# A change to a kernel

A Trainium2 kernel in raw Bass. Each change is traced through the code before it is run; then its result is given, and at the end why.

## The inputs

From the reference program:

~~~python
D_MODEL = 1024
BATCH = 1
SEQ = 1024
DEPTH = 1
LRU_WIDTH = D_MODEL
LRU_BLOCK_W = 256
LRU_BLOCKS = LRU_WIDTH // LRU_BLOCK_W
CONV_W = 4
LRU_C = 8.0
N_HEADS = 8
HEAD_DIM = D_MODEL // N_HEADS
ATTN_WIDTH = N_HEADS * HEAD_DIM
Q_BLOCK = 128
N_GROUPS = 4
EXPERTS_PER_GROUP = 8
N_EXPERTS = N_GROUPS * EXPERTS_PER_GROUP
TOP_K = 2
D_EXPERT = D_MODEL // 2
ROUTE_BLOCK = 128
EPS = 1e-6
IN_WIDTHS = (LRU_WIDTH, LRU_WIDTH, ATTN_WIDTH, ATTN_WIDTH, ATTN_WIDTH, N_HEADS, D_MODEL, D_MODEL)
IN_WIDTH = sum(IN_WIDTHS)
kernel_name = 'hybrid_rglru_fox_hmoe'
_drawn_inputs = setup_inputs
def setup_inputs(seed: int = 0) -> dict:
    key = jax.random.key(seed)
    ks = jax.random.split(key, 23)
    f32 = jnp.float32
    def nrm(k, shape, fan_in):
        return jax.random.normal(k, shape, f32) * (fan_in ** -0.5)
    u = jax.random.uniform(ks[9], (DEPTH, LRU_WIDTH), f32, minval=0.9, maxval=0.999)
    a0 = u ** (1.0 / LRU_C)
    return {
        'x': jax.random.normal(ks[0], (BATCH, SEQ, D_MODEL), f32),
        'g_mix': 1.0 + 0.05 * jax.random.normal(ks[1], (DEPTH, D_MODEL), f32),
        'w_in': nrm(ks[2], (DEPTH, D_MODEL, IN_WIDTH), D_MODEL),
        'conv_w': nrm(ks[3], (DEPTH, CONV_W, LRU_WIDTH), CONV_W),
        'conv_b': 0.02 * jax.random.normal(ks[4], (DEPTH, LRU_WIDTH), f32),
        'w_rg_a': nrm(ks[5], (DEPTH, LRU_BLOCKS, LRU_BLOCK_W, LRU_BLOCK_W), LRU_BLOCK_W),
        'b_rg_a': 0.02 * jax.random.normal(ks[6], (DEPTH, LRU_WIDTH), f32),
        'w_rg_x': nrm(ks[7], (DEPTH, LRU_BLOCKS, LRU_BLOCK_W, LRU_BLOCK_W), LRU_BLOCK_W),
        'b_rg_x': 0.02 * jax.random.normal(ks[8], (DEPTH, LRU_WIDTH), f32),
        'lru_lambda': jnp.log(a0) - jnp.log1p(-a0),
        'b_forget': 2.0 + 0.1 * jax.random.normal(ks[10], (DEPTH, N_HEADS), f32),
        'w_lru_out': nrm(ks[11], (DEPTH, LRU_WIDTH, D_MODEL), LRU_WIDTH),
        'w_attn_out': nrm(ks[12], (DEPTH, ATTN_WIDTH, D_MODEL), ATTN_WIDTH),
        'w_out': nrm(ks[13], (DEPTH, D_MODEL, D_MODEL), D_MODEL),
        'g_ffn': 1.0 + 0.05 * jax.random.normal(ks[14], (DEPTH, D_MODEL), f32),
        'w_route_group': nrm(ks[15], (DEPTH, D_MODEL, N_GROUPS), D_MODEL),
        'b_route_group': 0.01 * jax.random.normal(ks[16], (DEPTH, N_GROUPS), f32),
        'w_route_expert': nrm(ks[17], (DEPTH, D_MODEL, N_EXPERTS), D_MODEL),
        'b_route_expert': 0.01 * jax.random.normal(ks[18], (DEPTH, N_EXPERTS), f32),
        'w_exp_gate': nrm(ks[19], (DEPTH, N_EXPERTS, D_MODEL, D_EXPERT), D_MODEL),
        'w_exp_up': nrm(ks[20], (DEPTH, N_EXPERTS, D_MODEL, D_EXPERT), D_MODEL),
        'w_exp_down': nrm(ks[21], (DEPTH, N_EXPERTS, D_EXPERT, D_MODEL), D_EXPERT),
        'g_final': 1.0 + 0.05 * jax.random.normal(ks[22], (D_MODEL,), f32),
    }
def setup_inputs(seed=0):
    import zlib
    import numpy as np
    out = dict(_drawn_inputs(seed))
    spreads = {}
    factors = {'b_rg_a': 24.215,
     'b_rg_x': 7.984,
     'b_forget': 120.216,
     'b_route_group': 5.589,
     'b_route_expert': 3.73}
    for name, (base, spread) in spreads.items():
        noise = np.random.default_rng([zlib.crc32(name.encode()), seed]).standard_normal(out[name].shape)
        drawn = base * np.exp(spread * noise) if base else spread * noise
        out[name] = jnp.asarray(drawn.astype(out[name].dtype))
    for name, factor in factors.items():
        out[name] = (out[name] * factor).astype(out[name].dtype)
    return out
~~~

## The kernel

This version passes the check below. Parts that the changes do not touch are left out, as marked.

~~~python
from collections import namedtuple
import concourse.bass as bass
from concourse import mybir
F32 = mybir.dt.float32
F32R = mybir.dt.float32r
I32 = mybir.dt.int32
ALU = mybir.AluOpType
ACT = mybir.ActivationFunctionType
AX = mybir.AxisListType
P = 128
D = 1024
T = 1024
KD = D // P
NT = T // P
HALF = 512
# ... lines 16 to 23 left out
NE = NG * EG
FE = 512
# ... lines 26 to 31 left out
USED = ("A11", "S1", "S2", "A12", "S3", "S4", "A22")
# ... lines 33 to 39 left out
BLK = 96
MOST = -(-T // BLK)
MAXX = 2 * T // BLK + 2 * T // BLK % 2
RAW, SPLIT = 12, 3
RUN, DOWN_RUN = 2, 1
SLOTS = (NE + MAXX) * BLK
Programs = namedtuple("Programs", "sync gpsimd tensor scalar vector")
class Map:
    def __init__(self, nc, start, end):
        self.nc, self.at, self.end = nc, start, end
    def put(self, name, shape, dt=F32):
        size = 4
        for n in shape[1:]:
            size *= n
        place = self.nc.alloc_sbuf_tensor_at(name, shape, dt, offset=self.at)
        self.at += (size + 31) // 32 * 32
        assert self.at <= self.end, (name, self.at, self.end)
        return place
class Steps:
    def __init__(self, engine, sem, start=0):
        self.engine, self.sem, self.start, self.n = engine, sem, start, 0
    def did(self, instruction):
        instruction.then_inc(self.sem, 1)
        self.n += 1
        self.engine.wait_ge(self.sem, self.start + self.n)
class Kernel:
    def __init__(self, nc, ins, out):
# ... lines 67 to 69 left out
        dram = lambda name, shape, dt=F32: nc.dram_tensor(name, shape, dt).ap()
        self.qk_d = dram("qk_d", (NH, P, 4, T))
        self.v_d = dram("v_d", (NH // 2, 2, P, 2, NT, HD))
        self.sig_d = dram("sig_d", (2, KD, P, T))
        self.gelu_d = dram("gelu_d", (KD, P, T))
        self.bias_d = dram("bias_d", (NH, T))
# ... lines 76 to 84 stand in the diff
        fixed = Map(nc, low, high)
        self.ident = fixed.put("ident", [P, P])
        self.ones = fixed.put("ones", [P, P])
        self.zeros = fixed.put("zeros", [P, P])
# ... lines 89 to 92 left out
        self.wgt = fixed.put("wgt", [P, 2, NT])
        self.dest = fixed.put("dest", [P, 2, NT], I32)
# ... lines 95 to 97 left out
        low = fixed.at
# ... lines 99 to 101 left out
        self.act_start, self.high, self.fixed_end = mixer.at, high, fixed.at
# ... lines 103 to 105 left out
        self.work_start = mixer.at
# ... lines 107 to 125 left out
        self.ps = [nc.alloc_psum_tensor(f"ps{t}", [P, 2 * HALF], F32) for t in range(4)]
    def sem(self, name):
        self.stage_sems.append(self.nc.alloc_semaphore(name))
        return self.stage_sems[-1]
# ... lines 130 to 150 left out
    def product(self, pe, ps, s, c, chunks_in=None, by_half=False, order=range(KD), first_in=None):
        wh, wl = (w[s][:, :, c * P:(c + 1) * P] for w in (self.w_h, self.w_l))
        for half, n, k in ((half, n, k) for half in range(2 if by_half else 1) for n, k in enumerate(order)):
# ... lines 154 to 163 left out
    def product_rows(self, pe, ps, s, tile, uh, ul, ks=range(KD)):
        rows = slice(tile * P, (tile + 1) * P)
# ... lines 166 to 171 left out
        nc, k_ = self.nc, self
# ... lines 173 to 178 left out
        rstd = work.put("na_rstd", [P, NT])
        power = work.put("na_power", [P, NT])
        n_rows = (CONV_W + 6) * KD
        rows = work.put("na_rows", [n_rows, P])
# ... lines 183 to 186 left out
        squared, averaged, powered, scaled = (self.sem(f"na_{n}") for n in ("squared", "averaged", "powered", "scaled"))
        turned, high, low = self.sem("na_turned"), self.sem("na_high"), self.sem("na_low")
# ... lines 189 to 381 left out
        mm = self.product_rows(pe, self.value_ps(t), s, t, self.uh, self.ul)
# ... lines 383 to 416 left out
        nc, k_ = self.nc, self
# ... lines 418 to 425 left out
        fr, e, w1, dw, eq, before, c_sum = (
            work.put(f"d_{n}", [P, NH, NT]) for n in ("fr", "e", "w1", "dw", "eq", "before", "sum"))
# ... lines 428 to 572 left out
        nc, k_ = self.nc, self
# ... lines 574 to 577 left out
        stored, a_lo, mm = self.quad_stored, self.a_lo, self.half_mm
        copied, added, final, final_lo, t_low = (self.sem("wn_" + n) for n in ("copied", "added", "final", "final_lo", "t_low"))
# ... lines 580 to 594 left out
            def store(n, q):
                kind, i = HALVED[n]
                c, cols = q // 2, slice(q % 2 * HALF, (q % 2 + 1) * HALF)
                if n < NQK:
                    sp.wait_ge(final_lo, 4 * n + FINAL.index(q) + 1)
                    for part, st in enumerate((st_h, st_l)):
                        sp.dma_start(k_.qk_d[2 * i + c][:, 2 - 2 * "KQ".index(kind) + part, cols], quad(st, q).bitcast(F32))\
                            .then_inc(stored[q], 16)
                else:
                    sp.wait_ge(final, 4 * n + FINAL.index(q) + 1)
                    rows = k_.gelu_d if kind == "G" else k_.sig_d["LA".index(kind)]
                    sp.dma_start(rows[2 * i + c][:, cols], quad(st_l, q).bitcast(F32)).then_inc(stored[q], 16)
# ... lines 607 to 660 left out
            def finish(n, q):
                act.wait_ge(added, 7 * n + JOINED[q])
                result = quad(st_l, q).bitcast(F32)
                if n < NQK:
                    if n > 0:
                        act.wait_ge(stored[q], 16 * k_.quads_until(n))
                    act.activation(quad(st_h, q), result, ACT.Copy, scale=scale_of(n)).then_inc(final, 1)
                else:
                    act.activation(result, result, ACT.Gelu_apprx_tanh if HALVED[n][0] == "G" else ACT.Sigmoid).then_inc(final, 1)
# ... lines 670 to 737 left out
        nc, k_ = self.nc, self
# ... lines 739 to 755 left out
        sem = self.sem
# ... lines 757 to 761 left out
        t_done, a_done, root, mixed, own = (sem(f"lru_{n}") for n in ("t", "a", "root", "mixed", "own"))
        w_a, w_x = (self.ins[n][0].rearrange("b (c p) n -> b p c n", p=P) for n in ("w_rg_a", "w_rg_x"))
        zeroed, cleared, filled = sem("lru_zeroed"), sem("lru_cleared"), sem("lru_filled")
        zeros = self.zeros
# ... lines 766 to 1000 left out
        nc, k_ = self.nc, self
        n_pairs = D // WB // 2
        p0, self.pairs = self.pairs, self.pairs + n_pairs
        weights = self.ins["w_lru_out" if branch == 0 else "w_attn_out"][0]
# ... lines 1005 to 1165 left out
        nc, k_ = self.nc, self
# ... lines 1167 to 1179 left out
        sem = self.sem
        qk_in, v_in, bias_in, stored = k_.qk_in, k_.v_in, k_.bias_in, k_.o_stored
        names = ("mask", "masked", "s_mm", "least", "exped", "inverted", "t_mm", "hi", "lo", "pv_mm", "o_out")
        masks, masked, s_mm, least, exped, inverted, t_mm, hi, lo, pv_mm, o_out = (sem("at_" + n) for n in names)
        inv_stored, inv_in = ([sem(f"at_inv_{n}{g}") for g in range(2)] for n in ("stored", "in"))
# ... lines 1185 to 1216 left out
            def store(i, c, g):
                sp.wait_ge(o_out, 4 * i + 2 * c + 2 - g)
                sp.dma_start(k_.o_d[2 * i + c][:, g * HALF:(g + 1) * HALF], o_sb[g][:, :]).then_inc(stored[g], 16)
# ... lines 1220 to 1391 left out
    def project_first(self):
        nc, k_, ins = self.nc, self, self.ins
# ... lines 1394 to 1399 left out
        self.raw_end = mix_at
        high = Map(nc, self.work_start + 4 * KD * T, self.high)
        self.x2 = Map(nc, self.act_start, self.act_start + 4 * NT * D).put("x2", [P, NT, D])
        self.e_h = [high.put(f"e_h{r}", [P, 4, HALF], F32R) for r in range(SPLIT)]
# ... lines 1404 to 1412 stand in the diff
        q_l = Map(nc, q_at, mix_at).put("q_l", [P, 2, KD, WB], F32R)
        q_h = Map(nc, q_at + 2 * PIECE, mix_at).put("q_h", [P, 2, KD, WB], F32R)
        over_w = Map(nc, self.fixed_end, self.act_start)
        xn = [over_w.put(f"rt_xn{b}", [P, D]) for b in range(3)]
        xt, square, g_b = over_w.put("rt_xt", [P, KD, P]), over_w.put("rt_square", [P, D]), over_w.put("rt_g", [P, D])
        at_expert = [over_w.put(f"rt_ate{s}", [P, NT, NE]) for s in range(2)]
        at_rank = [over_w.put(f"rt_atr{s}", [P, NT, BLK]) for s in range(2)]
        put, sem = high.put, self.sem
# ... lines 1421 to 1423 left out
        zeros = put("rt_zeros", [BLK, NE + MAXX + 1], I32)
        total, mean, rstd, power = (put(f"rt_{n}", [P, NT]) for n in ("total", "mean", "rstd", "power"))
        i_grp, i_grp0, g_eq, grp = (put(f"rt_{n}", [P, 2, NG]) for n in ("igrp", "igrp0", "geq", "grp"))
        i_exp, i_exp0, eq, m_exp = (put(f"rt_{n}", [P, 2, NE]) for n in ("iexp", "iexp0", "eq", "mexp"))
# ... lines 1428 to 1434 stand in the diff
            put(f"rt_{n}", [P, NT]) for n in ("gmax", "m1", "m2", "gsum", "ex", "inv", "sel", "dst"))
        lists = Map(nc, mix_at + 3 * PIECE, self.work_start)
        rank_s = self.rank_s = lists.put("ls_rank", [P, NT + 1, NE])
        self.past, self.which = lists.put("ls_past", [P, NT, NE]), lists.put("ls_which", [1, NX])
# ... lines 1439 to 1441 left out
        self.before = Map(nc, lists.at, self.work_start).put("ls_before", [1, NX, NE])
        limit = self.limit = lists.put("ls_limit", [P, NE, MOST - 1])
        self.over = lists.put("ls_over", [P, NE, MOST - 1])
        weights = ins["w_out"][0]
# ... lines 1446 to 1454 left out
        const_in, zeroed, filled, consts, weighted = (sem("rt_" + n) for n in ("in", "zeroed", "filled", "consts", "weighted"))
        def sync(sp):
            sp.wait_ge(k_.w_used[1], p0)
            for t in range(NT):
                sp.dma_start(k_.x2[:, t, :], k_.x[t * P:(t + 1) * P, :]).then_inc(x_in[t], 16)
            rows = lambda w: w[0].rearrange("(k p) n -> p k n", p=P)
            sp.dma_start(b_r[:, 0:NG], ins["b_route_group"][0].partition_broadcast(P)).then_inc(const_in, 16)
            sp.dma_start(b_r[:, NG:NL], ins["b_route_expert"][0].partition_broadcast(P)).then_inc(const_in, 16)
            sp.dma_start(w_r[:, :, 0:NG], rows(ins["w_route_group"])).then_inc(const_in, 16)
            sp.dma_start(w_r[:, :, NG:NL], rows(ins["w_route_expert"])).then_inc(const_in, 16)
# ... lines 1465 to 1474 stand in the diff
            pool.memset(zeros[:, :], 0).then_inc(zeroed, 1)
# ... lines 1476 to 1544 left out
        def rest():
            rows_mm, rows_added = sem("pr_rows_mm"), sem("pr_rows_added")
            g_in, late_consts = sem("rt_g_in"), sem("rt_late")
            squared, averaged, powered, scaled = (sem("rt_" + n) for n in ("squared", "averaged", "powered", "scaled"))
            stored = [sem(f"rt_stored{b}") for b in range(3)]
            turned, copied, logit_mm, logit_out = (sem("rt_" + n) for n in ("turned", "copied", "logit", "logit_out"))
# ... lines 1551 to 1559 stand in the diff
                    sp.wait_ge(rows_added, t + 1)
                    sp.dma_start(k_.x2_d[t * P:(t + 1) * P, :], k_.x2[:, t, :]).then_inc(x2_stored, 16)
# ... lines 1562 to 1567 left out
            def gpsimd(pool):
                iota = lambda out, pattern, base, step, done: pool.iota(
                    out, pattern, base=base, channel_multiplier=step,
                    allow_small_or_imprecise_dtypes=True).then_inc(done, 1)
# ... lines 1572 to 1580 left out
                for j in range(2):
                    pool.indirect_dma_start(out=k_.xg[j][:, :], out_offset=None, in_=k_.xn_d,
                                            in_offset=bass.IndirectOffsetOnAxis(ap=k_.slots_i[0:BLK, j:j + 1], axis=0))\
                        .then_inc(k_.gathered[j], 16)
            def tensor(pe):
# ... lines 1586 to 1637 left out
                logit(NT - 1)
# ... lines 1639 to 1650 stand in the diff
                    act.wait_ge(logit_mm, t)
                    act.activation(xt[:, :, :], ps_t[:, :].rearrange("p (k t) -> p k t", t=P), ACT.Copy).then_inc(copied, 1)
                def store(t):
                    act.wait_ge(scaled, t + 1)
                    act.dma_start(k_.xn_d[t * P:(t + 1) * P, :], xn[t % 3][:, :]).then_inc(stored[t % 3], 16)
                for t in range(NT):
                    if t >= 1:
                        rows_turned(t - 1)
# ... lines 1659 to 1668 stand in the diff
                for m in range(SPLIT):
                    k_.piece_hi(act, (0, 0, m))
            def vector(dve):
                steps = Steps(dve, own)
                did = steps.did
                tt = lambda out, a, b, op: did(dve.tensor_tensor(out, a, b, op))
                over_last = lambda v, n: v.unsqueeze(2).to_broadcast([P, 2, n])
                dve.wait_ge(g_in, 16)
                def add_rows(t):
                    dve.wait_ge(rows_mm, t + 1)
                    part = k_.x2[:, t, HALF:D]
                    dve.tensor_tensor(part, part, half_ps(t), ALU.add).then_inc(rows_added, 1)
# ... lines 1681 to 1683 left out
                def normed(t):
# ... lines 1685 to 1697 left out
                def select(b):
                    to = batch(b)
# ... lines 1700 to 1730 left out
                def ranks(b):
                    to = batch(b)
# ... lines 1733 to 1759 left out
                did(dve.tensor_scalar(inv[:, :], ex[:, :], 1.0, None, ALU.add))
# ... lines 1761 to 1769 stand in the diff
        self.route = rest
# ... lines 1771 to 1778 left out
    def load_piece(self, eng, piece, kind, half, e, first=False):
        j, b, m = piece
        if not first:
            eng.wait_ge(self.e_used[m % SPLIT], 2 * j + m // SPLIT + 1 - RAW // SPLIT)
        run = DOWN_RUN if kind == "down" else RUN
        lanes = self.ins["w_exp_" + kind][0][e].rearrange("(k p r) n -> p k (r n)", p=P, r=run)
        n = lanes.shape[1] // 2
        slot, _ = self.raw_slot(piece)
# ... lines 1787 to 1789 left out
        slot, before = self.raw_slot(piece)
# ... lines 1791 to 1793 left out
        slot, before = self.raw_slot(piece)
# ... lines 1795 to 1801 left out
        slot, _ = self.raw_slot(piece)
# ... lines 1803 to 1805 left out
    def piece_done(self, eng, piece):
        j, b, m = piece
        eng.wait_ge(self.e_used[m % SPLIT], 2 * j + m // SPLIT + 1)
    def piece_products(self, pe, ps, rows_h, rows_l, piece, first_piece, last_piece):
        j, b, m = piece
        slot, _ = self.raw_slot(piece)
# ... lines 1812 to 1818 left out
    def down_products(self, pe, ps, ht_h, ht_l, piece, half):
        j, b, m = piece
        slot, _ = self.raw_slot(piece)
        pe.wait_ge(self.e_lo[m % SPLIT], 2 * j + m // SPLIT + 1)
        w_h, w_l = self.e_h[m % SPLIT], self.e_l[slot]
        for k in range(2):
            at = 2 * half + k
# ... lines 1826 to 1829 left out
    def experts(self):
        nc, k_ = self.nc, self
# ... lines 1832 to 1835 left out
        silu = work.put("e_silu", [BLK, FE])
        hid = work.put("e_hid", [BLK, FE])
        y_sb = [work.put(f"e_y{b}", [BLK, D]) for b in range(2)]
        assert work.at <= self.raw_end + 3 * 16 * HALF
        ht_h, ht_l, idx = self.ht_h, self.ht_l, self.e_idx
        cnt, extra, ends, shift = (Map(nc, self.list_end + 4 * NE * n, self.high).put(f"ls_{name}", [P, NE])
# ... lines 1842 to 1871 stand in the diff
        ps_g, ps_u, ps_y = k_.ps[1][0:BLK, 0:HALF], k_.ps[1][0:BLK, HALF:2 * HALF], k_.ps[3][0:BLK, :]
        ident = k_.ident[0:BLK, 0:BLK]
        n_over = MAXX
        def gather(pool, j, b, slots, t=None):
            if type(j) is not int or j >= 2:
                pool.wait_ge(x_mm, j - 1)
# ... lines 1878 to 1891 stand in the diff
            for k in range(KD):
                at = k % RUN * (KD // RUN) + k // RUN
                mm = pe.transpose(ps_x[:, k, :], xg[b][:, at * P:(at + 1) * P], ident)
# ... lines 1895 to 1901 left out
        def up(pe, j, b, half, piece):
            if half == 0:
                pe.wait_ge(hid_out, j)
# ... lines 1905 to 1917 left out
        def x_high(act, j, b, used):
# ... lines 1919 to 1921 left out
            act.activation(xt_h[b][:, :, :], ps_x, ACT.Copy).then_inc(x_hi, 1)
# ... lines 1923 to 1925 left out
        def act_silu(act, j, gate_piece):
# ... lines 1927 to 1939 stand in the diff
                k_.piece_done(act, last_down)
            act.activation(ht_h[:, :, :], ps_h, ACT.Copy).then_inc(h_hi, 1)
        def h_low(dve, j):
            dve.wait_ge(h_hi, j + 1)
            dve.tensor_tensor(ht_l[:, :, :], ps_h, ht_h[:, :, :].bitcast(F32), ALU.subtract).then_inc(h_lo, 1)
        def rows_out(act, j, b, down_piece):
            k_.piece_done(act, down_piece)
            act.wait_ge(y_stored[b], 16 * (j // 2))
            act.activation(y_sb[b][:, :], ps_y[:, :], ACT.Copy).then_inc(y_out, 1)
        def rows_store(act, j, b):
            act.wait_ge(y_out, j + 1)
            act.dma_start(k_.y_d[bass.ds(BLK * j, BLK), :], y_sb[b][:, :]).then_inc(y_stored[b], 16)
# ... lines 1952 to 1955 left out
        def beyond(engine, body, before=None, after=None):
# ... lines 1957 to 1969 left out
        def sync(sp):
            def body(j, b):
                for m, kind, half, e in k_.loads_of(j):
                    k_.load_piece(sp, (j, b, m), kind, half, e)
            for b in range(2):
                sp.wait_ge(gathered[b], 16)
# ... lines 1976 to 1983 stand in the diff
            body(NE - 2, 0)
# ... lines 1985 to 1990 left out
            sp.dma_start(g_b[:, :], k_.ins["g_final"].partition_broadcast(P)).then_inc(g_in, 16)
            for e in range(PLAIN):
                sp.wait_ge(normed, ENDING.index(e) + 1)
                sp.dma_start(k_.out[e * P:(e + 1) * P, :], far[e][:, :]).then_inc(out_stored, 16)
            def again(n):
                for t in range(NT):
                    sp.dma_start(k_.x2[:, t, :], k_.x2_d[t * P:(t + 1) * P, :]).then_inc(reloaded, 16)
                for t in range(NT):
                    sp.wait_ge(normed, len(ENDING) + t + 1)
                    sp.dma_start(k_.out[t * P:(t + 1) * P, :], far[t][:, :]).then_inc(again_stored, 16)
                sp.wait_ge(again_stored, 16 * NT)
            def all_out():
                sp.wait_ge(out_stored, 16 * PLAIN)
                sp.wait_ge(placed, 16 * (len(ENDING) - PLAIN))
# ... lines 2005 to 2016 stand in the diff
            for j in range(2, NE):
# ... lines 2018 to 2029 stand in the diff
            with pool.If(0 < n):
# ... lines 2031 to 2073 stand in the diff
        def tensor(pe):
            turn_x(pe, 0, 0)
# ... lines 2076 to 2106 left out
        def scalar(act):
# ... lines 2108 to 2147 left out
            def squares(e, done):
                rows, scratch, _, lanes = rows_of(e)
                act.activation(scratch, rows, ACT.Square, scale=ROOT, accum_out=mean[0:lanes, e:e + 1]).then_inc(squared, 1)
                act.wait_ge(squared, done)
                act.activation(rstd[0:lanes, e:e + 1], mean[0:lanes, e:e + 1], ACT.Sqrt, bias=small[0:lanes, :]).then_inc(rooted, 1)
# ... lines 2153 to 2170 stand in the diff
            steps = Steps(dve, list_own)
            did = steps.did
            tt = lambda out, a, b, op: did(dve.tensor_tensor(out, a, b, op))
# ... lines 2174 to 2187 left out
            def destinations():
                for s in range(2):
                    tt(k_.oh[s][:, :, :], k_.oh[s][:, :, :], e_base, ALU.mult)
                    did(dve.tensor_reduce(dst[s][:, :], k_.oh[s][:, :, :], AX.X, ALU.add))
                    dve.tensor_copy(k_.dest[:, s, :], dst[s][:, :]).then_inc(dest_out, 1)
                    dve.wait_ge(dest_out, s + 1)
            def blocks():
                tt(k_.before[:, :, :], ends[0:1, :].unsqueeze(1).to_broadcast([1, MAXX, NE]), k_.jj[:, :, :], ALU.is_le)
                did(dve.tensor_reduce(k_.which[:, :], k_.before[:, :, :], AX.X, ALU.add))
                did(dve.tensor_scalar(k_.which[:, :], k_.which[:, :], float(NE - 1), None, ALU.min))
                did(dve.tensor_copy(k_.blocks[:, 0:MAXX], k_.which[:, :]))
# ... lines 2199 to 2205 stand in the diff
                index(LATER, one)
                tt(dst[0][:, :], dst[0][:, :], dst[1][:, :], ALU.min)
                index(LOW, dst[0])
# ... lines 2209 to 2221 stand in the diff
                did(dve.scalar_tensor_tensor(out=last, in0=empty, scalar=float(T), in1=last, op0=ALU.mult, op1=ALU.add))
                token = k_.slots_i[0:BLK, NE - 1:NE]
# ... lines 2224 to 2247 stand in the diff
                hidden(dve, j, (j, b, 3))
                k_.piece_lo(dve, (j, b, 6))
# ... lines 2250 to 2266 left out
            in_pairs(dve, body, 3, NE // 2 - 1)
            body(NE - 2, 0, True)
# ... lines 2269 to 2294 stand in the diff
        with self.nc.Block() as block:
            @block.sync
            def _(sp):
# ... lines 2298 to 2300 left out
            def _(pool):
# ... lines 2302 to 2304 left out
            def _(pe):
# ... lines 2306 to 2308 left out
            def _(act):
# ... lines 2310 to 2312 left out
            def _(dve):
# ... lines 2314 to 2327 left out
def kernel(**inputs):
# ... lines 2329 to 2333 left out
    ins = {name: nc.dram_tensor(name, a.shape, mybir.dt.from_np(a.dtype), kind="ExternalInput").ap()
# ... lines 2335 to 2339 left out
~~~

## The check

Each version is built for the chip and then run in the instruction-level simulator with its race detector on. The run must end, and the outputs must be finite and agree with the reference within bounds. A version can fail by a data race, a semaphore race, a deadlock, NaN or inf, wrong values, a read of memory that it has not written, or a refusal by the build. The simulator fills memory that was never written with NaN and refuses most reads of bytes that still belong to an earlier tile. The race detector takes semaphore waits and drains, with what follows from them, as order. Queue order serves between TensorE's matmuls and transposes, except in the row-tile case below; on another engine it does not order a compute instruction's write after an earlier compute instruction's read, whatever the distance. It also counts as data races, when nothing orders them, two engines on one PSUM bank and 32-partition quadrant, reads included; two matmuls from different row tiles of one tiling mode into one bank and quadrant; and two Pool instructions in which different Q7 cores both read or both write the same 16 partitions, the cores being counted from each operand's start partition. A wait on an engine's compute instruction covers its earlier compute instructions. Most reads of SBUF or PSUM bytes last written under another tensor's name are refused, padding included.

## Change 1, to the kernel above

~~~diff
--- before.py
+++ after.py
@@ -76,9 +76,9 @@
         self.o_d = dram("o_d", (NH, P, T))
         self.inv_d = dram("inv_d", (2 * NH, P, 4))
         self.xn_d = dram("xn_d", (T, D))
-        self.slots_d = dram("slots_d", (2 * (SLOTS + BLK), 1), I32)
+        self.slots_d = dram("slots_d", (SLOTS + BLK, 1), I32)
         self.x2_d = dram("x2_d", (T, D))
-        self.front_d = dram("front_d", (T, 1), I32)
+        self.front_d = dram("front_d", (T, 3), I32)
         self.y_d = dram("y_d", (SLOTS, D))
         self.stage_sems = []
         low, high = (nc.SBUF_PARTITION_SIZE_BYTES - nc.sbuf_bytes_remaining + 31) // 32 * 32, nc.sbuf_usable_end
@@ -1404,9 +1404,8 @@
         self.xg = [high.put(f"e_xg{b}", [BLK, D]) for b in range(2)]
         self.ht_h = high.put("e_hth", [P, 4, BLK], F32R)
         self.ht_l = high.put("e_htl", [P, 4, BLK], F32R)
-        self.e_idx = [high.put(f"e_idx{b}", [BLK, 2], I32) for b in range(2)]
+        self.e_idx = [high.put(f"e_idx{b}", [BLK, 1], I32) for b in range(2)]
         tok = self.tok = high.put("rt_tok", [P, NT], I32)
-        self.rows_of = high.put("rows_of", [P, 6, NT], I32)
         self.final_at = high.at
         q_at = self.act_start + 4 * PIECE
         q_raw = Map(nc, q_at, mix_at).put("q_raw", [P, 2, KD, WB])
@@ -1428,7 +1427,6 @@
         logits, g_diff = put("rt_logits", [P, 2, NL]), put("rt_gdiff", [P, NT, NG])
         oh = self.oh = [put(f"rt_oh{s}", [P, NT, NE]) for s in range(2)]
         prod, before_t = put("rt_prod", [P, NT, NE]), put("rt_before_t", [P, NT + 1, NE])
-        self.slot_w = prod
         self.number = number
         e_base = self.e_base = put("rt_ebase", [P, NT, NE])
         gmax, m1, m2, gsum, ex, inv, sel, dst = (
@@ -1465,10 +1463,8 @@
             for s in range(2):
                 sp.dma_start(q_raw[:, s, :, :], k_.w_block(weights, WB * (2 + s))).then_inc(q_in[s], 16)
             sp.wait_ge(zeroed, 1)
-            for half in range(2):
-                sp.dma_start(k_.slots_d[half * (SLOTS + BLK):(half + 1) * (SLOTS + BLK), :].rearrange("(p n) a -> p (n a)", p=BLK),
-                             zeros[:, :]).then_inc(filled, 16)
-            sp.wait_ge(filled, 32)
+            sp.dma_start(k_.slots_d.rearrange("(p n) a -> p (n a)", p=BLK), zeros[:, :]).then_inc(filled, 16)
+            sp.wait_ge(filled, 16)
         def gpsimd(pool):
             pool.wait_ge(k_.w_used[1], p0)
             pool.memset(power[:, :], -0.5).then_inc(consts, 1)
@@ -1551,9 +1547,7 @@
             own, chosen, rank_mm, ranked, slots_mm, slots_out = (
                 sem("rt_" + n) for n in ("own", "chosen", "rank", "ranked", "slots", "slots_out"))
             to_exp, exped = sem("rt_to_exp"), sem("rt_exped")
-            spread = sem("rt_spread")
-            weigh_mm, x2_stored = self.weigh_mm, self.x2_stored = sem("rt_weigh"), sem("rt_x2_stored")
-            ps_w = self.ps_w = k_.ps[2][0:BLK, NE:2 * NE]
+            x2_stored = self.x2_stored = sem("rt_x2_stored")
             def sync(sp):
                 sp.dma_start(g_b[:, :], ins["g_ffn"][0].partition_broadcast(P)).then_inc(g_in, 16)
                 def keep(t):
@@ -1639,12 +1633,6 @@
                 slots(2)
                 rank(3)
                 slots(3)
-                pe.wait_ge(spread, 2)
-                for s in range(2):
-                    for t in range(NT):
-                        mm = pe.matmul(ps_w, at_rank[s][:, t, :], at_expert[s][:, t, :],
-                                       start=(s, t) == (0, 0), stop=(s, t) == (1, NT - 1))
-                mm.then_inc(weigh_mm, 1)
             def scalar(act):
                 def rows_turned(t):
                     act.wait_ge(turned, t + 1)
@@ -1659,10 +1647,11 @@
                     act.wait_ge(rows_added, t + 1)
                     act.activation(square[:, :], k_.x2[:, t, :], ACT.Square, accum_out=total[:, t:t + 1]).then_inc(squared, 1)
                     act.wait_ge(squared, t + 1)
-                    if t >= 1:
+                    if 1 <= t < NT - 1:
                         store(t - 1)
                 rows_turned(NT - 1)
-                store(NT - 1)
+                for t in (NT - 2, NT - 1):
+                    store(t)
                 act.wait_ge(to_exp, 2)
                 act.activation(g_diff[:, :, :], g_diff[:, :, :], ACT.Exp).then_inc(exped, 1)
                 act.activation(ex[:, :], ex[:, :], ACT.Exp).then_inc(exped, 1)
@@ -1761,9 +1750,6 @@
                 tt(inv[:, :], inv[:, :], gsum[:, :], ALU.mult)
                 did(dve.reciprocal(k_.wgt[:, 0, :], inv[:, :]))
                 tt(k_.wgt[:, 1, :], k_.wgt[:, 0, :], ex[:, :], ALU.mult)
-                for s in range(2):
-                    dve.tensor_tensor(at_expert[s][:, :, :], oh[s][:, :, :],
-                                      k_.wgt[:, s, :].unsqueeze(2).to_broadcast([P, NT, NE]), ALU.mult).then_inc(spread, 1)
                 for m in range(2):
                     k_.piece_lo(dve, (0, 0, m))
             return Programs(sync, gpsimd, tensor, scalar, vector)
@@ -1842,30 +1828,37 @@
                                    for n, name in enumerate(("cnt", "extra", "ends", "shift")))
         order = Map(nc, self.list_end + 16 * NE, self.high)
         dst = [order.put(f"ls_dst{s}", [P, NT]) for s in range(2)]
-        one, row = (order.put(f"ls_{n}", [P, NT]) for n in ("one", "row"))
+        swapped, kept, one, row = (order.put(f"ls_{n}", [P, NT]) for n in ("swapped", "kept", "one", "row"))
         warm = order.put("e_warm", [1, 2])
         final = Map(nc, self.final_at, self.high)
         g_b = final.put("cb_g", [P, D])
         mean, rstd = (final.put(f"cb_{n}", [P, NT + 1]) for n in ("mean", "rstd"))
         small, spare = (final.put(f"cb_{n}", [P, 1]) for n in ("small", "spare"))
-        tok_w = final.put("cb_tok_w", [P, 2, NT, 2], I32)
-        last_to, last_at, last_front = (final.put(f"cb_last_{n}", [BLK, 1], I32) for n in ("to", "at", "front"))
-        last_x = Map(nc, self.raw_end + 3 * 16 * HALF, self.work_start).put("cb_last_x", [BLK, D])
+        row_at = final.put("rows_of", [P, 5, NT], I32)
+        share = final.put("share", [P, 2, NT])
+        front = final.put("cb_front", [P, NT, 3], I32)
+        last_to, last_at = (final.put(f"cb_last_{n}", [BLK, 1], I32) for n in ("to", "at"))
+        last_of = final.put("cb_last_of", [BLK, 3], I32)
+        last_rows = Map(nc, self.raw_end + 3 * 16 * HALF, self.work_start)
+        last_x, last_y = (last_rows.put(f"cb_last_{n}", [BLK, D]) for n in ("x", "y"))
         over = {"near": Map(nc, self.work_start, self.high), "far": Map(nc, self.act_start + 4 * NT * D, self.raw_end)}
         near, far = ([over[n].put(f"cb_{n}{t}", [P, D]) for t in range(NT)] for n in ("near", "far"))
-        EARLY, LATER, LOW, HIGH, TO, FRONT = range(6)
+        EARLY, LATER, LOW, HIGH, TO = range(5)
+        LO, HI = range(2)
         sem = self.sem
         idx_in, y_stored = ([sem(f"e_{n}{b}") for b in range(2)] for n in ("idx", "stored"))
         x_mm, x_hi, x_lo, silu_out, hid_out, h_mm, h_hi, h_lo, y_out = (
             sem("e_" + n) for n in ("x_mm", "x_hi", "x_lo", "silu", "hid", "h_mm", "h_hi", "h_lo", "y_out"))
         list_own, dest_out, listed_out, scattered, ordered = (sem("ls_" + n) for n in ("own", "dest", "listed", "scattered", "ordered"))
         near_in, far_in = ([sem(f"cb_{n}_in{t}") for t in range(NT)] for n in ("near", "far"))
-        g_in, const, weights_out, last_in, last_added, squared, rooted, powered, normed, out_stored, placed, reloaded, again_stored = (
-            sem("cb_" + n) for n in ("g", "const", "weights", "last", "last_added", "squared", "rooted", "powered", "normed", "stored", "placed", "reloaded", "again"))
+        g_in, const, last_in, shared, front_added, early_added, later_added, last_added = (
+            sem("cb_" + n) for n in ("g", "const", "last", "shared", "front", "early", "later", "last_added"))
+        squared, rooted, powered, normed, out_stored, placed, reloaded, low_added, again_added, again_stored = (
+            sem("cb_" + n) for n in ("squared", "rooted", "powered", "normed", "stored", "placed", "reloaded", "low", "again", "again_out"))
         ROOT = D ** -0.5
         LAST = BLK * (NE - 1)
-        ENDING = (0, 1, 2, 3, 4, 5, NT, 6, 7)
-        PLAIN = 6
+        ENDING = (0, 1, 2, 3, NT, 4, 5, 6, 7)
+        PLAIN, BY_POOL = 4, 4
         rows_of = lambda e: (k_.x2[:, e, :], near[e][:, :], far[e][:, :], P) if e < NT else (last_x[:, :], y_sb[1][:, :], y_sb[0][:, :], BLK)
         by_chunk = lambda ps: ps.rearrange("p (k t) -> p k t", t=P)[:, :, 0:BLK]
         ps_x, ps_h = by_chunk(k_.ps[0][:, :]), by_chunk(k_.ps[2][:, 0:HALF])
@@ -1878,14 +1871,12 @@
             if t is not None:
                 pool.wait_ge(gathered[1 - b], 16 * ((j + 1) // 2))
                 pool.wait_ge(idx_in[b], 16 * (t // 2 + 1))
-                pool.wait_ge(hid_out, j)
                 load_slots(pool, j + 1, 1 - b)
                 slots = idx[b][:, 0:1]
             pool.indirect_dma_start(out=xg[b][:, :], out_offset=None, in_=k_.xn_d,
                                     in_offset=bass.IndirectOffsetOnAxis(ap=slots, axis=0)).then_inc(gathered[b], 16)
         def load_slots(pool, j, b):
-            pool.dma_start(idx[b][:, :], k_.slots_d[bass.ds(2 * BLK * j, 2 * BLK), :].rearrange("(p a) o -> p (a o)", a=2))\
-                .then_inc(idx_in[b], 16)
+            pool.dma_start(idx[b][:, :], k_.slots_d[bass.ds(BLK * j, BLK), :]).then_inc(idx_in[b], 16)
         def turn_x(pe, j, b):
             pe.wait_ge(gathered[b], 16 * (j // 2 + 1))
             pe.wait_ge(x_lo, j)
@@ -1927,13 +1918,11 @@
             k_.piece_done(act, gate_piece)
             act.wait_ge(hid_out, j)
             act.activation(silu[:, :], ps_g, ACT.Silu).then_inc(silu_out, 1)
-        def hidden(dve, j, up_piece, weight=None):
+        def hidden(dve, j, up_piece):
             dve.wait_ge(silu_out, j + 1)
             k_.piece_done(dve, up_piece)
             dve.wait_ge(h_mm, j)
-            weight = k_.slot_w[0:BLK, 0, bass.ds(j, 1)] if weight is None else weight
-            dve.scalar_tensor_tensor(out=hid[:, :], in0=silu[:, :], scalar=weight, in1=ps_u, op0=ALU.mult, op1=ALU.mult)\
-                .then_inc(hid_out, 1)
+            dve.tensor_tensor(hid[:, :], silu[:, :], ps_u, ALU.mult).then_inc(hid_out, 1)
         def h_high(act, j, last_down):
             act.wait_ge(h_mm, j + 1)
             if last_down is not None:
@@ -1976,8 +1965,6 @@
             for m in (4, 5):
                 k_.load_piece(sp, (0, 0, m), "gate", m - 4, 1, True)
             for m, kind, half, e in k_.loads_of(0):
-                if m == RAW - 1:
-                    sp.wait_ge(k_.weigh_mm, 1)
                 k_.load_piece(sp, (0, 0, m), kind, half, e, True)
             body(1, 1)
             in_pairs(sp, body, 1, NE // 2 - 1)
@@ -2005,12 +1992,12 @@
             beyond(sp, other, before=all_out, after=again)
             all_out()
         def gpsimd(pool):
-            def indexed(to, of, index, done, add=False):
-                pool.indirect_dma_start(out=to, out_offset=None, in_=of, in_offset=bass.IndirectOffsetOnAxis(ap=index, axis=0),
-                                        **({"compute_op": ALU.add} if add else {})).then_inc(done, 16)
-            def add_rows(which, t, done):
+            def indexed(to, of, index, done):
+                pool.indirect_dma_start(out=to, out_offset=None, in_=of,
+                                        in_offset=bass.IndirectOffsetOnAxis(ap=index, axis=0)).then_inc(done, 16)
+            def rows(which, t, to, done):
                 upto = {EARLY: LAST - BLK, LATER: LAST}.get(which, SLOTS)
-                indexed(k_.x2[:, t, :], k_.y_d[0:upto, :], k_.rows_of[:, which, t:t + 1], done, add=True)
+                indexed(to[t][:, :], k_.y_d[0:upto, :], row_at[:, which, t:t + 1], done[t])
             def all_stored(n):
                 pool.wait_ge(y_stored[0], 16 * (NE // 2 + (n + 1) // 2))
                 pool.wait_ge(y_stored[1], 16 * (NE // 2 + n // 2))
@@ -2018,12 +2005,13 @@
                 gather(pool, j, j % 2, k_.slots_i[0:BLK, j:j + 1])
                 if j == NE // 2:
                     pool.wait_ge(ordered, 7)
-                    pool.dma_start(k_.front_d.rearrange("(p t) a -> p (t a)", p=P), k_.rows_of[:, FRONT, :]).then_inc(last_in, 16)
+                    pool.dma_start(k_.front_d.rearrange("(p t) a -> p (t a)", p=P), front[:, :, :].rearrange("p t a -> p (t a)"))\
+                        .then_inc(last_in, 16)
                     pool.wait_ge(k_.x2_stored, 16 * NT)
                     indexed(last_x[:, :], k_.x2_d, k_.slots_i[0:BLK, NE - 1:NE], last_in)
                 if j == NE // 2 + 1:
                     pool.wait_ge(last_in, 32)
-                    indexed(last_front[:, :], k_.front_d, last_at[:, 0:1], last_in)
+                    indexed(last_of[:, :], k_.front_d, last_at[:, 0:1], last_in)
             pool.wait_ge(dest_out, 2)
             pool.wait_ge(listed_out, 1)
             n = pool.value_load(k_.blocks[0:1, n_over:n_over + 1], min_val=0, max_val=MAXX)
@@ -2031,43 +2019,42 @@
                 for s in range(2):
                     for t in range(NT):
                         pool.indirect_dma_start(
-                            out=k_.slots_d.rearrange("(p a) o -> p (a o)", a=2),
-                            out_offset=bass.IndirectOffsetOnAxis(ap=k_.dest[:, s, t:t + 1], axis=0),
-                            in_=tok_w[:, s, t, :], in_offset=None).then_inc(scattered, 16)
+                            out=k_.slots_d, out_offset=bass.IndirectOffsetOnAxis(ap=k_.dest[:, s, t:t + 1], axis=0),
+                            in_=k_.tok[:, t:t + 1], in_offset=None).then_inc(scattered, 16)
                 pool.wait_ge(scattered, 16 * 2 * NT)
             load_slots(pool, NE, 0)
             pool.memset(small[:, :], EPS).then_inc(const, 1)
             k_.piece_in(pool, (NE - 1, 1, 4))
             pool.wait_ge(y_stored[0], 16 * (NE // 2 - 1))
             pool.wait_ge(y_stored[1], 16 * (NE // 2 - 1))
+            k_.piece_done(pool, (NE - 2, 0, 3))
             for t in range(NT):
-                add_rows(EARLY, t, near_in[t])
+                rows(EARLY, t, near, near_in)
             pool.wait_ge(y_stored[0], 16 * (NE // 2))
             pool.wait_ge(last_in, 48)
+            indexed(last_y[:, :], k_.y_d[0:LAST, :], last_of[:, 0:1], last_in)
             for t in range(NT):
-                pool.wait_ge(near_in[t], 16)
-                add_rows(LATER, t, far_in[t])
-                if t == 1:
-                    indexed(last_x[:, :], k_.y_d[0:LAST, :], last_front[:, 0:1], last_in, add=True)
+                rows(LATER, t, far, far_in)
+            for t in range(BY_POOL, NT):
+                pool.wait_ge(shared, t + 1 - BY_POOL)
+                pool.tensor_tensor(k_.x2[:, t, :], k_.x2[:, t, :], near[t][:, :], ALU.add).then_inc(front_added, 1)
             def scatter(e, index):
-                _, _, rows, _ = rows_of(e)
+                _, _, done, _ = rows_of(e)
                 pool.wait_ge(normed, ENDING.index(e) + 1)
-                pool.indirect_dma_start(out=k_.out, out_offset=bass.IndirectOffsetOnAxis(ap=index, axis=0), in_=rows,
+                pool.indirect_dma_start(out=k_.out, out_offset=bass.IndirectOffsetOnAxis(ap=index, axis=0), in_=done,
                                         in_offset=None, bounds_check=T - 1, oob_is_err=False).then_inc(placed, 16)
-            for t in range(PLAIN, NT):
-                scatter(t, k_.rows_of[:, TO, t:t + 1])
-            pool.wait_ge(out_stored, 16 * PLAIN)
-            scatter(NT, last_to[:, 0:1])
+            for e in ENDING[PLAIN + 1:]:
+                scatter(e, row_at[:, TO, e:e + 1])
+                if e == PLAIN:
+                    pool.wait_ge(out_stored, 16 * PLAIN)
+                    scatter(NT, last_to[:, 0:1])
             def again(n):
                 all_stored(n)
                 pool.tensor_tensor(spare[:, :], small[:, :], small[:, :], ALU.mult).then_inc(const, 1)
                 pool.wait_ge(const, 2)
-                pool.wait_ge(reloaded, 16 * NT)
-                for which in (LOW, HIGH):
-                    for t in range(NT):
-                        if which == HIGH:
-                            pool.wait_ge(far_in[t], 32)
-                        add_rows(which, t, far_in[t])
+                for t in range(NT):
+                    rows(LOW, t, near, near_in)
+                    rows(HIGH, t, far, far_in)
             beyond(pool, lambda j, b, t: gather(pool, j, b, None, t), after=again)
             pool.wait_ge(idx_in[0], 16 * (n // 2 + 1))
             pool.wait_ge(idx_in[1], 16 * ((n + 1) // 2))
@@ -2153,18 +2140,21 @@
             act.wait_ge(const, 1)
             act.activation(warm[:, 1:2], small[0:1, :], ACT.Sqrt)
             act.wait_ge(y_stored[1], 16 * (NE // 2 - 1))
+            for t in range(BY_POOL, NT):
+                act.wait_ge(near_in[t], 16)
+                act.activation(near[t][:, :], near[t][:, :], ACT.Copy, scale=share[:, LO, t:t + 1]).then_inc(shared, 1)
             for at, e in enumerate(ENDING):
                 if e < NT:
-                    act.wait_ge(far_in[e], 16)
+                    act.wait_ge(later_added, e + 1)
                 else:
-                    act.wait_ge(last_added, 1)
+                    act.wait_ge(last_added, 2)
                 squares(e, at + 1)
             def last_rows():
                 rows_out(act, NE - 1, 1, (NE - 1, 1, 5))
                 rows_store(act, NE - 1, 1)
             def again(n):
                 for t in range(NT):
-                    act.wait_ge(far_in[t], 48)
+                    act.wait_ge(again_added, t + 1)
                     squares(t, len(ENDING) + t + 1)
             beyond(act, other, before=last_rows, after=again)
         def vector(dve):
@@ -2199,7 +2189,9 @@
                 dve.tensor_copy(k_.blocks[:, MAXX:MAXX + 1], ends[0:1, NE - 1:NE]).then_inc(listed_out, 1)
             listed_rows = Steps(dve, ordered)
             def row_order():
-                index = lambda which, of: listed_rows.did(dve.tensor_copy(k_.rows_of[:, which, :], of[:, :]))
+                index = lambda which, of: listed_rows.did(dve.tensor_copy(row_at[:, which, :], of[:, :]))
+                tt(swapped[:, :], dst[0][:, :], dst[1][:, :], ALU.is_gt)
+                tt(kept[:, :], dst[0][:, :], dst[1][:, :], ALU.is_le)
                 tt(row[:, :], dst[0][:, :], dst[1][:, :], ALU.max)
                 index(HIGH, row)
                 did(dve.tensor_scalar(one[:, :], row[:, :], float(LAST - 1), None, ALU.min))
@@ -2209,13 +2201,12 @@
                 did(dve.tensor_scalar(one[:, :], dst[0][:, :], float(LAST - BLK - 1), None, ALU.min))
                 index(EARLY, one)
                 did(dve.tensor_scalar(one[:, :], dst[0][:, :], float(LAST - 1), None, ALU.min))
-                index(FRONT, one)
+                listed_rows.did(dve.tensor_copy(front[:, :, 0], one[:, :]))
             def endings():
-                did(dve.tensor_copy(row[:, :], k_.rows_of[:, HIGH, :]))
                 did(dve.tensor_scalar(row[:, :], row[:, :], float(LAST), float(T), ALU.is_ge, ALU.mult))
                 did(dve.tensor_copy(one[:, :], k_.tok[:, :]))
                 tt(row[:, :], row[:, :], one[:, :], ALU.add)
-                listed_rows.did(dve.tensor_copy(k_.rows_of[:, TO, :], row[:, :]))
+                listed_rows.did(dve.tensor_copy(row_at[:, TO, :], row[:, :]))
                 last, empty = one[0:BLK, 0:1], row[0:BLK, 0:1]
                 did(dve.tensor_copy(last, k_.slots_i[0:BLK, NE - 1:NE]))
                 tt(empty, k_.number[0:BLK, 0:1], cnt[0:BLK, NE - 1:NE], ALU.is_ge)
@@ -2224,24 +2215,31 @@
                 did(dve.tensor_scalar(last_at[:, :], token, P - 1, NT.bit_length() - 1, ALU.bitwise_and, ALU.logical_shift_left))
                 did(dve.tensor_scalar(last_to[:, :], token, P.bit_length() - 1, None, ALU.logical_shift_right))
                 did(dve.tensor_tensor(last_at[:, :], last_at[:, :], last_to[:, :], ALU.bitwise_or))
-                for s in range(2):
-                    did(dve.tensor_copy(tok_w[:, s, :, 0], k_.tok[:, :]))
-                    did(dve.tensor_copy(tok_w[:, s, :, 1].bitcast(F32), k_.wgt[:, s, :]))
                 listed_rows.did(dve.tensor_copy(last_to[:, :], last))
-            def finish(e, done):
-                rows, _, to, lanes = rows_of(e)
+                for which, of_kept, of_swapped in ((HI, 1, 0), (LO, 0, 1)):
+                    tt(one[:, :], kept[:, :], k_.wgt[:, of_kept, :], ALU.mult)
+                    tt(row[:, :], swapped[:, :], k_.wgt[:, of_swapped, :], ALU.mult)
+                    tt(share[:, which, :], one[:, :], row[:, :], ALU.add)
+                    did(dve.tensor_copy(front[:, :, 1 + which].bitcast(F32), share[:, which, :]))
+            def add(of, which, t, done):
+                dve.scalar_tensor_tensor(out=k_.x2[:, t, :], in0=of[t][:, :], scalar=share[:, which, t:t + 1],
+                                         in1=k_.x2[:, t, :], op0=ALU.mult, op1=ALU.add).then_inc(done, 1)
+            def add_last(of, which):
+                dve.scalar_tensor_tensor(out=last_x[:, :], in0=of, scalar=last_of[:, 1 + which:2 + which].bitcast(F32),
+                                         in1=last_x[:, :], op0=ALU.mult, op1=ALU.add).then_inc(last_added, 1)
+            def root(e, done):
+                _, _, _, lanes = rows_of(e)
                 dve.wait_ge(rooted, done)
                 dve.reciprocal(rstd[0:lanes, e:e + 1], rstd[0:lanes, e:e + 1]).then_inc(powered, 1)
+            def norm(e, done):
+                of, _, to, lanes = rows_of(e)
                 dve.wait_ge(powered, done)
-                dve.scalar_tensor_tensor(out=to, in0=rows, scalar=rstd[0:lanes, e:e + 1],
+                dve.scalar_tensor_tensor(out=to, in0=of, scalar=rstd[0:lanes, e:e + 1],
                                          in1=g_b[0:lanes, :], op0=ALU.mult, op1=ALU.mult).then_inc(normed, 1)
             x_low(dve, 0, 0)
             for m in (2, 3):
                 k_.piece_lo(dve, (0, 0, m))
             x_low(dve, 1, 1)
-            dve.wait_ge(k_.weigh_mm, 1)
-            dve.tensor_copy(k_.slot_w[0:BLK, 0, :], k_.ps_w).then_inc(weights_out, 1)
-            dve.wait_ge(weights_out, 1)
             def body(j, b, last=False):
                 for m in (4, 5):
                     k_.piece_lo(dve, (j, b, m))
@@ -2269,26 +2267,51 @@
             j, b = NE - 1, 1
             k_.piece_lo(dve, (j, b, 4))
             hidden(dve, j, (j, b, 3))
+            h_low(dve, j)
             k_.piece_lo(dve, (j, b, 5))
-            h_low(dve, j)
+            for t in range(BY_POOL):
+                dve.wait_ge(near_in[t], 16)
+                add(near, LO, t, early_added)
+            dve.wait_ge(last_in, 64)
+            add_last(last_y[:, :], LO)
             dve.wait_ge(g_in, 16)
             for at, e in enumerate(ENDING):
-                if ENDING[min(at + 1, NT)] == NT:
+                if e < NT:
+                    if e < BY_POOL:
+                        dve.wait_ge(early_added, e + 1)
+                    else:
+                        dve.wait_ge(front_added, e + 1 - BY_POOL)
+                    dve.wait_ge(far_in[e], 16)
+                    add(far, HI, e, later_added)
+                else:
                     k_.piece_done(dve, (NE - 1, 1, 5))
-                    dve.wait_ge(last_in, 64)
-                    dve.tensor_tensor(last_x[:, :], last_x[:, :], ps_y[:, :], ALU.add).then_inc(last_added, 1)
-                finish(e, at + 1)
+                    dve.wait_ge(last_added, 1)
+                    add_last(ps_y[:, :], HI)
+                if at >= 2:
+                    norm(ENDING[at - 2], at - 1)
+                if at >= 1:
+                    root(ENDING[at - 1], at)
+            norm(ENDING[-2], NT)
+            root(ENDING[-1], NT + 1)
+            norm(ENDING[-1], NT + 1)
             def other(j, b, t):
                 k_.piece_lo(dve, (j, b, 0))
                 x_low(dve, j, b)
                 for m in (1, 2, 3, 4):
                     k_.piece_lo(dve, (j, b, m))
-                hidden(dve, j, (j, b, 3), idx[b][:, 1:2].bitcast(F32))
+                hidden(dve, j, (j, b, 3))
                 k_.piece_lo(dve, (j, b, 5))
                 h_low(dve, j)
             def again(n):
+                dve.wait_ge(reloaded, 16 * NT)
                 for t in range(NT):
-                    finish(t, len(ENDING) + t + 1)
+                    dve.wait_ge(near_in[t], 32)
+                    add(near, LO, t, low_added)
+                    dve.wait_ge(low_added, t + 1)
+                    dve.wait_ge(far_in[t], 32)
+                    add(far, HI, t, again_added)
+                    root(t, len(ENDING) + t + 1)
+                    norm(t, len(ENDING) + t + 1)
             beyond(dve, other, after=again)
         return Programs(sync, gpsimd, tensor, scalar, vector)
     def run(self, *stages):
~~~

### Trace

1. Hunks in order.
- DRAM: `slots_d` halves to (SLOTS+BLK,1); `front_d` becomes (T,3).
- `e_idx` becomes [BLK,1]; `rows_of` leaves `high`; `slot_w` is dropped.
- One zero fill of `slots_d`, `filled` 16.
- `spread`, `weigh_mm`, `ps_w` and the weigh matmuls go.
- `store` order: tiles 6 and 7 after `rows_turned(7)`.
- New tiles `swapped`, `kept`, `row_at`, `share`, `front`, `last_of`, `last_y`; new semaphores; `ENDING = (0,1,2,3,NT,4,5,6,7)`, `PLAIN = BY_POOL = 4`.
- `gather` loses `hid_out`; `hidden` loses its weight; SP loses `weigh_mm`.
- Pool: plain gathers into `near`, `far`, `last_y`; Pool adds for t = 4..7; new scatter order; new `again`.
- ACT scales `near[4..7]`. DVE: `share`, `add`, `add_last`, `root`/`norm` pipelined, new `again`.

2. Constants: BLK 96, MAXX = 21+1 = 22, SLOTS = 54·96 = 5184. The fill covers 5280 = 96·55 elements; `zeros` is [96, 55]. Shapes agree.

3. Space of `last_rows`: two [96,1024] fp32 tiles, 8192 bytes from `raw_end + 24576`. `raw_end = mix_at`, and the mixed region is left out; the total cannot be formed. `final` gains 160+64+96+32 bytes against 128 for `tok_w` and 192 for `rows_of` removed.

4. Removed waits. SP's `weigh_mm` held raw piece RAW-1 off `at_rank`/`at_expert` while the weigh matmuls read them. Those tiles are still read by `slots(3)` on PE. Is piece 11 ordered after it? SP waits `gathered[b]` 16; those gathers index `slots_i`, which comes from the slots matmuls, so the order follows through that chain. The `hid_out` wait in `gather` protected `idx[1-b][:, 1:2]` from being reloaded under `hidden`; that read is gone, and the previous gather's read of `idx[1-b]` is covered by `gathered[1 - b]`. DVE's `weigh_mm` wait guarded only `ps_w`.

5. Store order. `xn[t % 3]`: t=1..6 store tiles 0..5, then 6 and 7. `normed(t)` reuses a buffer three tiles later: tile 7 needs store 4, issued at t=5; tile 6 needs store 3. Both come early enough, no cycle.

6. `ordered` count. `row_order`: HIGH, LATER, LOW, EARLY, front0 = 5; `endings`: TO = 6, `last_to` = 7. Pool still does `pool.wait_ge(ordered, 7)` and then DMAs all of `front[:, :, :]`, including columns 1 and 2. Those columns are written in the loop that follows `listed_rows.did(dve.tensor_copy(last_to[:, :], last))`, by `did(dve.tensor_copy(front[:, :, 1 + which]...))`, which increments `list_own`, not `ordered`. In the old code the `tok_w` writes stood before the seventh increment; the new writes stand after it. So `ordered >= 7` does not cover them. Does another Pool wait cover them? The DMA follows `gather(pool, 16, ...)`, which waits `x_mm >= j - 1 = 15`. `x_mm` comes from `turn_x(pe, j)`; the count 15 is turn 14, which waits `x_lo >= 14`, raised by DVE's `x_low` of block 13. A wait on a DVE compute instruction covers its earlier ones, so the writes are covered if `endings()` is called before `x_low(13)`. The call site is in lines 2250 to 2266, left out. `in_pairs(dve, body, 3, NE // 2 - 1)` starts at pair 3, so blocks 0..5 are written out by hand, and the list routines, static one-time code, have their place there; `endings()` inside the looped pairs would raise `ordered` repeatedly, against the fixed count 7. With the call before block 6, `x_low(13)` is later and the chain Pool ← `x_mm` ← `x_lo` closes the question. The same chain orders `share` for later Pool-gated readers.

7. `row` in `endings`. The reload from HIGH is removed. `row_order` writes `row = max(dst0, dst1)` and afterwards `one`, `dst[0]`, `row_at` and column 0 of `front`, not `row`. `blocks` does not touch `row`. The value survives, under its own name. `swapped`/`kept` are formed before `dst[0]` becomes the min. HI = kept·wgt1 + swapped·wgt0 is the weight of the larger row; LO mirrors it. Overwriting `one` after the `last_to` copy read it is ordered by that step's self-wait.

8. Values. Experts differ, so low row is below LAST when no overflow exists; EARLY is clamped to LAST-BLK-1, which is wrong only if the low row is in expert 30, where the high is expert 31 and the token is redirected by TO to ≥ T and handled by `last_x`. `last_x = x2 + LO·last_y + HI·ps_y`, with `last_of` columns 1 = LO, 2 = HI matching `front[:, :, 1 + which]`. Row (p·8+t) of `front_d` holds three values, and `last_at` = (tok&127)<<3 | tok>>7 selects it. Consistent.

9. `near` overlays `work_start` upward: `e_h`, `xg`, `ht`, `e_idx`, `tok`, `final` sit in `high` starting at `work_start + 4·KD·T` = +32768, and `near` spans 8·4096 = 32768 bytes, so it ends just below `e_h`. What lies under it is left out. Before, `near` was only written by the squares. Now Pool writes it after `piece_done(pool, (NE-2,0,3))`. The up products of block 30, piece 3... block 31 also needs `xt[1]`. Block 31 still uses `(31,1,3)` as its up piece. Whether these operands lie under `near` is not printed. `far` lies between `x2` and `raw_end`, over raw slots; its gathers follow `y_stored[0] >= 16·16`, the store of block 30, and `piece_in(31,1,4)`. Pieces 3..5 of block 31 remain in use; their slots are not printed. In the old code `far` was first written after ACT had reached the endings. No printed line shows an overlap.

10. Semaphore runs. `last_in`: 16+16+16+16 = 64; DVE waits the total 64, Pool waits 32 and 48 at totals. `shared` 1..4 from ACT in order; `front_added` 1..4; `early_added` 1..4; `later_added` counts e = 0..7 in order, e+1 matches. `last_added` 1 then 2. `rooted`, `powered`, `normed` follow ENDING order. DVE at step `at` needs `rooted >= at`, which needs ACT's squares of `ENDING[at-1]`, whose add is already issued. ACT's `shared` needs only `near_in`. No cycle.

11. WAR checks. `norm(e)` writes `far[e]` after `add` read it: chain `later_added` → ACT squares → `rooted` → DVE. Squares write `near[e]` after `early_added`/`front_added` → `later_added`. `rstd` reciprocal and `norm` are linked by `powered`. Pool adds touch distinct tiles, each core on its own partitions. `y_sb[0]` written by `norm(NT)` after the block 30 store, through `last_in` 64.

12. Scatter: `ENDING[5:]` = 4,5,6,7; after e=4, `out_stored` 64, then NT. `placed` = 5·16 matches `len(ENDING) - PLAIN`. Rows overlapping with `last_to` are dropped by TO in tiles 4..7 and ordered by `out_stored` for 0..3.

13. `again`: `b_forget` and route biases are scaled mildly; overflow beyond 96 tokens per expert (mean 64) is plausible. Pool regathers into `near`/`far` after `all_stored(n)`; SP's reads of `far[0..3]` are ordered via `all_out` → weight loads → extra blocks → `y_stored`, which holds for n ≥ 1. Pool's own scatters from `far[4..7]` are covered by `placed` in the same chain. `near_in`, `far_in` 32 are totals; `again_added` → squares → `rooted` matches.

14. Weighing. No printed line gives a certain fault. The riskiest new access is the DMA of `front` columns 1 and 2 under `ordered >= 7`, closed by `pool.wait_ge(x_mm, j - 1)` through `x_lo`. The overlays of `near` and `far` stay a possible race. The forecast is a pass.

Verdict before the run: it passes the check (chance of passing: 62 in 100).

### Result

The version passed the check. It also gave the right result on a Trainium2 chip.

## Why change 1 passed

A near version read memory that it had not written, or went out of bounds:

~~~text
RuntimeError: Attempt to read data for sbuf tensor cb_front_10033 (id: 273) accessed memory that's potentially conflicting with
  - rt_oh0_5389 (line 54, 
~~~

From that version to this one:

~~~diff
--- before.py
+++ after.py
@@ -79,5 +79,5 @@
         self.slots_d = dram("slots_d", (SLOTS + BLK, 1), I32)
         self.x2_d = dram("x2_d", (T, D))
-        self.front_d = dram("front_d", (T, 4), I32)
+        self.front_d = dram("front_d", (T, 3), I32)
         self.y_d = dram("y_d", (SLOTS, D))
         self.stage_sems = []
@@ -1837,7 +1837,7 @@
         row_at = final.put("rows_of", [P, 5, NT], I32)
         share = final.put("share", [P, 2, NT])
-        front = final.put("cb_front", [P, NT, 4], I32)
+        front = final.put("cb_front", [P, NT, 3], I32)
         last_to, last_at = (final.put(f"cb_last_{n}", [BLK, 1], I32) for n in ("to", "at"))
-        last_of = final.put("cb_last_of", [BLK, 4], I32)
+        last_of = final.put("cb_last_of", [BLK, 3], I32)
         last_rows = Map(nc, self.raw_end + 3 * 16 * HALF, self.work_start)
         last_x, last_y = (last_rows.put(f"cb_last_{n}", [BLK, D]) for n in ("x", "y"))
~~~

The new DMA `pool.dma_start(k_.front_d..., front[:, :, :].rearrange("p t a -> p (t a)"))` reads the whole of `front`. That tile lives in `final = Map(nc, self.final_at, self.high)`, over bytes that routing tiles such as `rt_oh0` held earlier. The check refuses most reads of bytes last written under another tensor's name, padding included, and this DMA's read is one of them, so every column must first be written as `cb_front`.

`final.put("cb_front", [P, NT, 3], I32)` keeps this right. Column 0 is written in `row_order`, and columns `1 + which` (1 and 2) in `endings`, which makes all 24 words per partition. The near version declared 4 columns; its fourth, 8 words per partition, had no writer. The message names that pair, `cb_front` against `rt_oh0`. The kernel before the change had no such tile and copied `k_.rows_of[:, FRONT, :]`, written whole by `index(FRONT, one)`. The `last_of` reads use columns 0 to 2 only, so the stale column would likely not reach the output on a chip (not run).

The second risk is order. Columns 1 and 2 are written after the seventh `ordered` increment, so `pool.wait_ge(ordered, 7)` does not cover them. They are likely covered by `pool.wait_ge(x_mm, j - 1)` through `x_lo`, since a wait on an engine's compute instruction covers its earlier compute instructions. The call site of `endings()` is left out.

The trace in hindsight. The forecast was right. Steps 6 and 8 decided it: they named the writer of each of the three `front` columns and the chain `x_mm` ← `x_lo`, though neither asked whose bytes lay under `final`. Step 13 is false in "`b_forget` and route biases are scaled mildly": the `b_forget` factor is 120.216; only the route biases (5.589, 3.73) are mild. Step 3 leaves out the 32 bytes of the removed `last_front`; with them the tiles added and removed balance at 352 bytes. Step 6 guessed where `endings()` is called; steps 3, 4, 9 and 13 rested on left-out lines. The result settles the space for `last_y`, the order of the `front` writes and the `near`/`far` overlays on the path that ran; whether `again` ran is not shown.

To carry over. When a change adds a multi-column tile in an overlaid SBUF region and copies it whole by DMA, name the writer of every column under the new name, pad columns included. Then check that the DMA's waits cover the last of those writes.
